# A change to a kernel

A Trainium2 kernel in Tile for eight cores. Each change is traced through the code before it is run; then its result is given, and at the end why.

## The inputs

From the reference program:

~~~python
D_MODEL = 2048
BATCH = 1
SEQ = 256
DEPTH = 1
CHUNK = 64
EPS = 1e-6
SSM_D_INNER = 2048
SSM_HEAD_DIM = 64
SSM_HEADS = SSM_D_INNER // SSM_HEAD_DIM
SSM_GROUPS = 4
SSM_HEADS_PER_GROUP = SSM_HEADS // SSM_GROUPS
SSM_STATE = 128
SSM_CONV = 4
SSD_CHUNK = 64
SSM_CONV_DIM = SSM_D_INNER + 2 * SSM_GROUPS * SSM_STATE
ATTN_HEADS = 16
ATTN_HEAD_DIM = 128
ATTN_D = ATTN_HEADS * ATTN_HEAD_DIM
IDX_HEADS = 16
IDX_HEAD_DIM = 64
TOPK_MAX = 256
ATTN_SCALE = ATTN_HEAD_DIM ** -0.5
IDX_SCALE = (IDX_HEAD_DIM ** -0.5) * (IDX_HEADS ** -0.5)
N_BRANCHES = 2
IN_SPLITS = (
    SSM_D_INNER,
    SSM_CONV_DIM,
    SSM_HEADS,
    ATTN_D,
    ATTN_D,
    ATTN_D,
    ATTN_D,
    IDX_HEADS * IDX_HEAD_DIM,
    IDX_HEAD_DIM,
    IDX_HEADS,
    N_BRANCHES * D_MODEL,
)
D_IN = sum(IN_SPLITS)
BRANCH_IN = SSM_D_INNER + ATTN_D
kernel_name = "hybrid_ssd_dsa_gated_block"
_drawn_inputs = setup_float32
def setup_float32(seed: int = 0) -> dict:
    key = jax.random.key(0)
    ks = jax.random.split(key, 14)
    f32 = jnp.float32
    x = jax.random.normal(ks[0], (BATCH, SEQ, D_MODEL), f32)
    w_in = jax.random.normal(ks[1], (DEPTH, D_MODEL, D_IN), f32) * D_MODEL ** -0.5
    conv_w = jax.random.normal(ks[2], (DEPTH, SSM_CONV, SSM_CONV_DIM), f32) * SSM_CONV ** -0.5
    conv_b = jax.random.normal(ks[3], (DEPTH, SSM_CONV_DIM), f32) * 0.02
    dt0 = jnp.exp(jax.random.uniform(ks[4], (DEPTH, SSM_HEADS), f32, np.log(1e-3), np.log(1e-1)))
    dt_bias = dt0 + jnp.log(-jnp.expm1(-dt0))
    a_log = jnp.log(jax.random.uniform(ks[5], (DEPTH, SSM_HEADS), f32, 1.0, 16.0))
    d_skip = 1.0 + 0.1 * jax.random.normal(ks[6], (DEPTH, SSM_HEADS), f32)
    gn_m = 1.0 + 0.02 * jax.random.normal(ks[7], (DEPTH, SSM_D_INNER), f32)
    gate_bias = 0.02 * jax.random.normal(ks[8], (DEPTH, N_BRANCHES * D_MODEL), f32)
    w_branch = jax.random.normal(ks[9], (DEPTH, BRANCH_IN, D_MODEL), f32) * (BRANCH_IN // N_BRANCHES) ** -0.5
    w_out = jax.random.normal(ks[10], (DEPTH, D_MODEL, D_MODEL), f32) * D_MODEL ** -0.5
    norm_in = 1.0 + 0.02 * jax.random.normal(ks[11], (DEPTH, D_MODEL), f32)
    norm_final = 1.0 + 0.02 * jax.random.normal(ks[12], (D_MODEL,), f32)
    return {"x": x, "w_in": w_in, "conv_w": conv_w, "conv_b": conv_b, "dt_bias": dt_bias,
            "a_log": a_log, "d_skip": d_skip, "gn_m": gn_m, "gate_bias": gate_bias,
            "w_branch": w_branch, "w_out": w_out, "norm_in": norm_in, "norm_final": norm_final}
def setup_float32(seed=0):
    import zlib
    import numpy as np
    out = dict(_drawn_inputs(seed))
    spreads = {}
    factors = {'conv_b': 13.696,
     'gn_m': 85.09,
     'gate_bias': 8.0,
     'norm_in': 3.484,
     'norm_final': 24.634,
     'd_skip': 49.142}
    for name, (base, spread) in spreads.items():
        noise = np.random.default_rng([zlib.crc32(name.encode()), seed]).standard_normal(out[name].shape)
        drawn = base * np.exp(spread * noise) if base else spread * noise
        out[name] = __import__('jax').numpy.asarray(drawn.astype(out[name].dtype))
    for name, factor in factors.items():
        out[name] = (out[name] * factor).astype(out[name].dtype)
    return out
def setup_inputs():
    return {k: jnp.asarray(v).astype(jnp.bfloat16) for k, v in setup_float32(0).items()}
~~~

## The kernel

This version passes the check below.

~~~python
from contextlib import ExitStack
import numpy as np
import ml_dtypes
from concourse import mybir, bass
from concourse.masks import make_identity
BF = mybir.dt.bfloat16
F32 = mybir.dt.float32
ALU = mybir.AluOpType
ACT = mybir.ActivationFunctionType
AX = mybir.AxisListType
GROUPS = [list(range(8))]
NEG = -1e30
ATTN_SCALE = 128 ** -0.5
SHARD = ("core_a", "core_b", "hbm")
C_Z, C_X, C_B, C_C, C_DT = 0, 2048, 4096, 4608, 5120
C_Q, C_K, C_V, C_GA = 5152, 7200, 9248, 11296
C_QI, C_KI, C_GM, C_GB = 13344, 14368, 14448, 16496
def input_shard_spec():
    return {
        "x": (None, None, SHARD),
        "norm_in": (None, SHARD),
        "w_branch": (None, None, SHARD),
        "w_out": (None, None, SHARD),
        "gn_m": (None, SHARD),
        "dt_bias": (None, SHARD),
        "a_log": (None, SHARD),
        "d_skip": (None, SHARD),
        "norm_final": (SHARD,),
    }
def _constants():
    parts = {}
    parts["r512"] = np.full((128, 1), 1 / 512)
    s, t = np.arange(128)[:, None], np.arange(128)[None, :]
    parts["tri"] = np.where(t < s, 0.0, 1.0)
    parts["negm"] = np.where(t < s, NEG, 0.0)
    parts["delta"] = np.zeros((128, 24))
    parts["delta"][np.arange(96), np.arange(96) % 24] = 1
    selh = np.zeros((128, 4, 128))
    for h in range(4):
        for base in (0, 4, 8):
            selh[base + h, h, :] = 1
    parts["selh"] = selh.reshape(128, 512)
    er = np.zeros((128, 4, 4, 24))
    for i in range(4):
        hh, g = divmod(i, 2)
        for r in range(4):
            er[2 * (4 * g + r) + hh, i, r, :] = 1
    parts["er"] = er.reshape(128, 384)
    offs, o = {}, 0
    for k, v in parts.items():
        offs[k] = (o, v.shape[1])
        o += v.shape[1]
    return np.concatenate(list(parts.values()), axis=1).astype(ml_dtypes.bfloat16), offs
def _visible():
    rows = []
    for r in range(8):
        for t in list(range(64 + 8 * r, 72 + 8 * r)) + list(range(128 + 16 * r, 144 + 16 * r)):
            rows.append(np.where(np.arange(256) < (t // 64 + 1) * 64, 0.0, NEG))
    return np.stack(rows).astype(ml_dtypes.bfloat16)
def kernel(tc, ins, outs):
    nc = tc.nc
    x, w_in = ins["x"], ins["w_in"]
    const_np, off = _constants()
    const_d = nc.inline_tensor(const_np, name="consts")
    vis_d = nc.inline_tensor(_visible(), name="vis")
    with ExitStack() as es:
        P = es.enter_context(tc.sbuf_pool(name="sb", bufs=1))
        W = es.enter_context(tc.sbuf_pool(name="wk", bufs=2))
        W8 = es.enter_context(tc.sbuf_pool(name="w8", bufs=9))
        PS = es.enter_context(tc.psum_pool(name="ps", bufs=6))
        PT = es.enter_context(tc.psum_pool(name="pt", bufs=2))
        def ps_tile(shape):
            return PS.tile([128, 512], F32, name="mm")[: shape[0], : shape[1]]
        def tpose(out_dtype):
            t = PT.tile([128, 512], F32, name="tp")[:]
            return t.bitcast(BF) if out_dtype == BF else t
        def w8():
            return W8.tile([128, 16, 256], BF, name="w8")
        qown = P.tile([128, 8, 24], BF, name="qown")
        bcA = P.tile([128, 8, 256], BF, name="bcA")
        bias0 = P.tile([128, 128], BF, name="bias0")
        bias1 = P.tile([128, 256], BF, name="bias1")
        ssall = P.tile([128, 8, 2], F32, name="ssall")
        ymA = [P.tile([128, 8, 256], BF, name=f"ymA{j}") for j in range(2)]
        yaA = P.tile([128, 8, 512], BF, name="yaA")
        mgA = [[P.tile([128, 8, 128], BF, name=f"mgA{t}{c}") for c in range(2)] for t in range(2)]
        finA = [P.tile([128, 8, 256], BF, name=f"finA{t}") for t in range(2)]
        xTs = [P.tile([128, 8, 256], BF, name=f"xT{j}") for j in range(2)]
        ssX = P.tile([128, 9, 2], F32, name="ssX")
        ssE = [P.tile([128, 17], F32, name=f"ssE{t}") for t in range(2)]
        ssA = [s[:, 0:16].rearrange("p (r o) -> p r o", o=2) for s in ssE]
        t1 = P.tile([128, 2, 2, 128], F32, name="t1")
        wrm = t1[:].rearrange("p a b c -> p (a b c)").bitcast(BF)[:, 0:512]
        nc.vector.memset(wrm, 0.0)
        ident = P.tile([128, 128], BF, name="ident")
        make_identity(nc, ident[:])
        ident = ident[:]
        nc.vector.memset(ssX[:, 8, :], 1e-6)
        for s in ssE:
            nc.vector.memset(s[:, 16:17], 1e-6)
        nc.vector.memset(bias0[0:64, 0:64], 0.0)
        nc.vector.memset(bias0[0:64, 64:128], NEG)
        wM = P.tile([128, 16, 112], BF, name="wM")
        shared = [*xTs, ssX, wM, qown, bcA, bias0, bias1, ssall, *ymA, yaA, *mgA[0], *mgA[1], *finA, *ssE]
        cc = es.enter_context(tc.collective(replica_groups=GROUPS, shared_outs=[s[:] for s in shared], sems=21))
        es.enter_context(tc.manual_schedule())
        def gather(k, *pairs, **pat):
            pat = pat or {"repeat": "R p f -> S p R f"}
            inc = sum(cc.remote_dma_broadcast_einops(dst, src, remote_sem=cc.sems[k], **pat) for dst, src in pairs)
            cc.wait_inc(cc.sems[k], inc, acquire=[dst for dst, _ in pairs])
        pw = PT.tile([128, 512], F32, name="tp")
        def warm_up(n):
            for _ in range(n):
                nc.tensor.matmul(pw[:], lhsT=wrm[:, 0:128], rhs=wrm, start=True, stop=True)
        xres = P.tile([128, 2, 256], BF, name="xres")
        gcol = P.tile([128, 2], BF, name="gcol")
        cst = P.tile([128, const_np.shape[1]], BF, name="cst")
        nc.scalar.dma_start(out=xres[:], in_=x[0].rearrange("(t p) d -> p t d", p=128))
        with nc.allow_non_contiguous_dma(reason="per-channel scalars"):
            nc.scalar.dma_start(out=gcol[:], in_=ins["norm_in"][0].rearrange("(k p) -> p k", p=128))
        pid = nc.sync.partition_id()
        warm = P.tile([128, 1], F32, name="warm")
        nc.scalar.activation(warm[:], t1[:, 0, 0, 0:1], ACT.Tanh)
        def C(name, rows=128):
            o, n = off[name]
            return cst[:rows, o:o + n]
        wv = w_in[0].rearrange("(k p) c -> p k c", p=128)
        queue = []
        def stream(out, in_, small=False, after=None):
            d = nc.sync.dma_start(out=out, in_=in_)
            if small:
                return
            if after is None and len(queue) >= 4:
                after = queue[-4]
            if after is not None:
                tc.add_manual_dep(d.ins, after.ins.name,
                                  mybir.DependencyInfo(mybir.DependencyClass.Sync, mybir.DependencyReason.DATA), reason="loads in flight")
            queue.append(d)
        def load_k(t, src, split):
            step = 16 // split
            for s in range(split):
                stream(t[:, s * step:(s + 1) * step, :], src[:, s * step:(s + 1) * step, :])
            return t
        def load_w(o):
            return load_k(w8(), wv[:, :, bass.ds(o, 256)], 4)
        wX = w8()
        by_parity = [slice(8 * i + j, 8 * i + j + 7, 2) for j in range(2) for i in range(2)]
        def load_wX(s, after=None):
            stream(wX[:, by_parity[s], :], wv[:, by_parity[s], bass.ds(pid * 256 + C_X, 256)], after=after)
        load_wX(0)
        load_wX(1)
        warm_up(4)
        gT = P.tile([128, 2], F32, name="gT")
        nc.vector.tensor_copy(gT[:], gcol[:])
        ssx = P.tile([128, 2], F32, name="ssx")
        junk = P.tile([128, 2, 256], BF, name="junk")
        turned = [ps_tile([128, 256]).bitcast(BF)[:, 0:256] for _ in range(2)]
        mine = [P.tile([128, 256], BF, name=f"xTm{j}") for j in range(2)]
        for j in range(2):
            for t in range(2):
                nc.tensor.transpose(turned[j][:, t * 128:(t + 1) * 128], xres[:, t, j * 128:(j + 1) * 128], ident)
        warm_up(5)
        nc.vector.tensor_scalar(mine[0][:], turned[0], gT[:, 0:1], None, ALU.mult)
        turn_odd = nc.scalar.activation(mine[1][:], turned[1], ACT.Copy, scale=gT[:, 1:2])
        for j in range(2):
            gather((18, 19)[j], (xTs[j][:], mine[j][:]))
        nc.scalar.activation(junk[:, 0, :], xres[:, 0, :], ACT.Square, scale=2048 ** -0.5, accum_out=ssx[:, 0:1])
        nc.vector.tensor_tensor_reduce(junk[:, 1, :], xres[:, 1, :], xres[:, 1, :], 1 / 2048, 0.0, ALU.mult, ALU.add, ssx[:, 1:2])
        gather(20, (ssX[:, 0:8, :], ssx[:]))
        load_wX(2, turn_odd)
        load_wX(3)
        wZ = load_w(pid * 256 + C_Z)
        wQ = load_w(pid * 256 + C_Q)
        wMl = P.tile([128, 2, 112], BF, name="wMl")
        stream(wMl[:, :, 0:80], wv[:, bass.ds(pid * 2, 2), C_KI:C_KI + 80], small=True)
        stream(wMl[:, :, 80:112], wv[:, bass.ds(pid * 2, 2), C_DT:C_DT + 32], small=True)
        wQI = load_k(P.tile([128, 16, 128], BF, name="wQI"), wv[:, :, bass.ds(pid * 128 + C_QI, 128)], 4)
        wBC = load_k(P.tile([128, 16, 128], BF, name="wBC"), wv[:, :, bass.ds((pid % 2) * 512 + (pid // 2) * 128 + C_B, 128)], 4)
        q = nc.gpsimd
        rows1 = P.tile([120, 128], BF, name="rows1")
        rows2 = P.tile([128, 128], BF, name="rows2")
        q.memset(rows2[:], 0.0)
        q.dma_start(out=rows1[0:96, :], in_=ins["conv_w"][0].rearrange("k (b p) -> (k b) p", p=128))
        q.dma_start(out=rows1[96:120, :], in_=ins["conv_b"][0].rearrange("(b p) -> b p", p=128))
        q.dma_start(out=rows2[0:32, :], in_=ins["gate_bias"][0].rearrange("(b p) -> b p", p=128))
        q.dma_start(out=rows2[32:34, :], in_=ins["gn_m"][0].rearrange("(k p) -> k p", p=128))
        hv = P.tile([128, 10], BF, name="hv")
        q.dma_start(out=hv[:, 0:4], in_=ins["dt_bias"][0].partition_broadcast(128))
        q.dma_start(out=hv[:, 4:8], in_=ins["a_log"][0].partition_broadcast(128))
        with nc.allow_non_contiguous_dma(reason="per-head scalars"):
            for h in range(2):
                q.dma_start(out=hv[64 * h:64 * h + 64, 8:10], in_=ins["d_skip"][0].rearrange("(j h) -> h j", h=2)[h].partition_broadcast(64))
        pidp = nc.gpsimd.partition_id()
        vis = P.tile([24, 256], BF, name="vis_sb")
        q.dma_start(out=vis[:], in_=vis_d[bass.ds(pidp * 24, 24), :])
        q.memset(cst[:, off["selh"][0]:], 0.0)
        ones = P.tile([128, 128], BF, name="ones")
        q.memset(ones[:], 1.0)
        mhalf = P.tile([128, 2], F32, name="mhalf")
        q.memset(mhalf[:], -0.5)
        u = P.tile([128, 3, 260], F32, name="u")
        q.memset(u[:, :, 0:4], 0.0)
        a3 = P.tile([128, 2, 128], BF, name="a3")
        wown = P.tile([128, 24], BF, name="wown")
        kT = P.tile([128, 2, 256], BF, name="kTi")
        selw = P.tile([128, 4, 128], BF, name="selw")
        rel = P.tile([128, 4, 256], BF, name="rel")
        for pad in (a3, wown, kT, selw, rel):
            q.memset(pad[:], 0.0)
        def rsqrt(out, total):
            nc.gpsimd.tensor_tensor(out, total, mhalf[:, :total.shape[1]], ALU.pow)
        low = off["selh"][0]
        stream(cst[:, 0:low], const_d[:, 0:low], small=True)
        stream(cst[0:16, low:], const_d[0:16, low:], small=True)
        wK = load_w(pid * 256 + C_K)
        wVv = load_w(pid * 256 + C_V)
        wGA = load_w(pid * 256 + C_GA)
        wG = [load_w(pid * 256 + C_GM)]
        rss = P.tile([128, 2], F32, name="rss")
        def xT(k, t0=0, t1=256):
            return xTs[k % 2][:, k // 2, t0:t1]
        def split2(cols, n):
            parts = P.tile([128, 2, 2], BF, name=f"{n}_s")
            nc.vector.tensor_copy(parts[:, 0, :], cols)
            nc.vector.tensor_tensor(parts[:, 1, :], cols, parts[:, 0, :], ALU.subtract)
            return parts
        def spread(parts):
            ps = ps_tile([128, 256])
            for t in range(2):
                for i in range(2):
                    nc.tensor.matmul(ps[:, t * 128:(t + 1) * 128], lhsT=parts[:, i, t:t + 1].to_broadcast([128, 128]), rhs=ident,
                                     start=i == 0, stop=i == 1)
            return ps
        def proj(w, c0, m, tok0=0, mid=None):
            ps = ps_tile([m, 256 - tok0])
            mid = {8: mid} if callable(mid) else mid or {}
            for k in range(16):
                if k in mid:
                    mid[k]()
                nc.tensor.matmul(ps, lhsT=w[:, k, c0:c0 + m], rhs=xT(k, tok0), start=k == 0, stop=k == 15)
            return ps
        def proj2(w, mids=(), order=range(16)):
            ps = [ps_tile([128, 256]) for _ in range(2)]
            for kq in range(4):
                if kq in mids:
                    mids[kq]()
                for c in range(2):
                    for i in range(4 * kq, 4 * kq + 4):
                        k = order[i]
                        nc.tensor.matmul(ps[c], lhsT=w[:, k, c * 128:(c + 1) * 128], rhs=xT(k), start=i == 0, stop=i == 15)
            return ps
        def normed_half(ps):
            half = W.tile([128, 256], F32, name="half")
            nc.vector.scalar_tensor_tensor(half[:], ps, 0.5, rb[:], ALU.mult, ALU.mult)
            return half
        def tanh(a):
            th = W.tile([128, 256], F32, name="th")
            nc.scalar.activation(th[:], a, ACT.Tanh)
            return th
        def silu_of(o, th, half):
            nc.vector.scalar_tensor_tensor(o[:], th[:], 1.0, half, ALU.add, ALU.mult)
        psX = proj2(wX, order=[*range(0, 16, 2), *range(1, 16, 2)])
        nc.vector.tensor_reduce(rss[:], ssX[:].rearrange("p r o -> p o r"), AX.X, ALU.add)
        rsqrt(rss[:], rss[:])
        wG.append(load_w(pid * 256 + C_GB))
        wbv = ins["w_branch"][0].rearrange("(k p) c -> p k c", p=128)
        wbr = [load_k(w8(), wbv[:, b * 16:(b + 1) * 16, :], 4) for b in range(2)]
        rsd = rss
        cw = P.tile([128, 4, 3], F32, name="cw")
        cbias = P.tile([128, 3], F32, name="cbias")
        rb = P.tile([128, 256], F32, name="rb")
        gbias = P.tile([128, 2, 2], F32, name="gbias")
        gn = P.tile([128, 2], F32, name="gn")
        hvf = P.tile([128, 10], F32, name="hvf")
        pidv = nc.vector.partition_id()
        def params():
            ps1 = tpose(BF)
            nc.tensor.transpose(ps1[:, 0:120], rows1[:], ident[0:120, 0:120])
            cwv = ps1[:, 0:96].rearrange("p (k b) -> p k b", b=24)
            nc.vector.tensor_scalar(cw[:, :, 0:2], cwv[:, :, bass.ds(pidv * 2, 2)], 0.5, None, ALU.mult)
            bcb = (pidv % 2) * 4 + pidv // 2 + 16
            nc.vector.tensor_scalar(cw[:, :, 2:3], cwv[:, :, bass.ds(bcb, 1)], 0.5, None, ALU.mult)
            nc.vector.tensor_scalar(cbias[:, 0:2], ps1[:, bass.ds(pidv * 2 + 96, 2)], 0.5, None, ALU.mult)
            nc.vector.tensor_scalar(cbias[:, 2:3], ps1[:, bass.ds(bcb + 96, 1)], 0.5, None, ALU.mult)
        rparts = split2(rss[:], "rsd")
        def rows():
            ps = spread(rparts)
            nc.vector.tensor_copy(rb[:], ps)
            ps2 = tpose(BF)
            nc.tensor.transpose(ps2[:, 0:128], rows2[:], ident)
            nc.vector.tensor_scalar(gbias[:], ps2[:, 0:32].rearrange("p (b c) -> p b c", c=16)[:, :, bass.ds(pidv * 2, 2)], 0.5, None, ALU.mult)
            nc.vector.tensor_copy(gn[:], ps2[:, 32:34])
            nc.vector.tensor_copy(hvf[:], hv[:])
        dtb, dcol = hvf[:, 0:4], hvf[:, 8:10]
        acc = [P.tile([128, 256], F32, name=f"acc{i}") for i in range(3)]
        cv = [P.tile([128, 256], BF, name=f"cv{i}") for i in range(3)]
        def conv_in(i, ps):
            nc.vector.tensor_tensor(u[:, i, 4:260], ps, rb[:], ALU.mult)
            nc.scalar.activation(acc[i][:], u[:, i, 4:260], ACT.Identity, scale=cw[:, 3, i:i + 1], bias=cbias[:, i:i + 1])
        def tap(i, k):
            nc.vector.scalar_tensor_tensor(acc[i][:], u[:, i, 1 + k:257 + k], cw[:, k, i:i + 1], acc[i][:], ALU.mult, ALU.add)
        psZ = proj2(wZ, mids={1: params, 2: rows})
        aneg = P.tile([128, 4], F32, name="aneg")
        nc.scalar.activation(aneg[:], hvf[:, 4:8], ACT.Exp)
        gather(14, (wM[:].rearrange("p (r k) c -> p r (k c)", k=2), wMl[:].rearrange("p k c -> p (k c)")))
        conv_in(0, psX[0])
        conv_in(1, psX[1])
        for k in range(3):
            for i in range(2):
                tap(i, k)
        thx = [tanh(acc[i][:]) for i in range(2)]
        for i in range(2):
            silu_of(cv[i], thx[i], acc[i][:])
        hz, thz = [], []
        for j in range(2):
            hz.append(normed_half(psZ[j]))
            thz.append(tanh(hz[j][:]))
        pida = nc.scalar.partition_id()
        def qk_drain(ps, sc, name):
            o = P.tile([128, 256], BF, name=name)
            nc.vector.scalar_tensor_tensor(o[:], ps, sc, rb[:], ALU.mult, ALU.mult)
            return o
        psQ = proj2(wQ)
        zs = [P.tile([128, 256], F32, name=f"zs{j}") for j in range(2)]
        for j in range(2):
            silu_of(zs[j], thz[j], hz[j][:])
        qT = [qk_drain(psQ[j], ATTN_SCALE, f"qT{j}") for j in range(2)]
        nc.vector.tensor_copy(wM[:, :, 80:84], wM[:, :, bass.ds(pidv * 4 + 80, 4)])
        psq = proj(wQI, 0, 128, 64)
        qall = P.tile([128, 8, 24], BF, name="qall")
        nc.scalar.copy(qall[:, :, 0:8], psq[:, 0:64].rearrange("p (s f) -> p s f", f=8))
        nc.scalar.copy(qall[:, :, 8:24], psq[:, 64:192].rearrange("p (s f) -> p s f", f=16))
        gather(0, (qown[:], qall[:]), rearrange="R p S f -> S p R f")
        psM = ps_tile([128, 256])
        kw = P.tile([128, 2, 80], BF, name="kw")
        dtx = P.tile([128, 2, 4], F32, name="dtx")
        for t in range(2):
            pm = psM[:, t * 128:t * 128 + 84]
            for k in range(16):
                nc.tensor.matmul(pm, lhsT=xT(k, t * 128, (t + 1) * 128), rhs=wM[:, k, 0:84], start=k == 0, stop=k == 15)
        for t in range(2):
            nc.vector.tensor_scalar(kw[:, t, :], psM[:, t * 128:t * 128 + 80], rsd[:, t:t + 1], None, ALU.mult)
        for t in range(2):
            nc.vector.scalar_tensor_tensor(dtx[:, t, :], psM[:, t * 128 + 80:t * 128 + 84], rsd[:, t:t + 1], dtb, ALU.mult, ALU.add)
        dte = P.tile([128, 2, 4], F32, name="dte")
        nc.scalar.activation(dte[:], dtx[:], ACT.Abs)
        nc.scalar.activation(dte[:], dte[:], ACT.Exp, scale=-1.0)
        def keys():
            pkw = tpose(BF)
            for t in range(2):
                nc.tensor.transpose(pkw[0:80, t * 128:(t + 1) * 128], kw[:, t, :], ident)
            nc.vector.tensor_copy(kT[0:64, 0, :], pkw[0:64, 0:256])
            nc.scalar.copy(kT[64:128, 1, :], pkw[0:64, 0:256])
            nc.scalar.copy(wown[0:16, 0:8], pkw[64:80, bass.ds(pida * 8 + 64, 8)])
            nc.scalar.copy(wown[0:16, 8:24], pkw[64:80, bass.ds(pida * 16 + 128, 16)])
        psB = proj(wBC, 0, 128, mid=keys)
        psw = tpose(F32)
        prel = []
        def scores():
            for i in range(4):
                nc.tensor.matmul(psw[0:96, i * 24:(i + 1) * 24], lhsT=C("er")[:, i * 96:(i + 1) * 96], rhs=wown[:], start=True, stop=True)
            for hh in range(2):
                ps = ps_tile([96, 512])
                for g in range(2):
                    nc.tensor.matmul(ps[:, g * 256:(g + 1) * 256], lhsT=qown[:, 4 * g:4 * g + 4, :].rearrange("p r t -> p (r t)"),
                                     rhs=kT[:, hh, :], start=True, stop=True)
                prel.append(ps.rearrange("p (g s) -> p g s", g=2))
        psK = [proj(wK, 0, 128, mid={6: scores})]
        conv_in(2, psB)
        nc.vector.tensor_tensor(selw[0:96, :, 0:24], psw[0:96, 0:96].rearrange("p (i t) -> p i t", t=24),
                                C("delta", 96).unsqueeze(1).to_broadcast([96, 4, 24]), ALU.mult)
        for k in range(3):
            tap(2, k)
        for hh in range(2):
            nc.scalar.activation(rel[0:96, 2 * hh:2 * hh + 2, :], prel[hh], ACT.Relu)
        thb = tanh(acc[2][:])
        psc = ps_tile([128, 256])
        for i in range(4):
            nc.tensor.matmul(psc, lhsT=selw[:, i, :], rhs=rel[:, i, :], start=i == 0, stop=i == 3)
        silu_of(cv[2], thb, acc[2][:])
        gather(1, (bcA[:], cv[2][:]))
        nc.scalar.activation(dte[:], dte[:], ACT.Ln, bias=1.0)
        nc.scalar.activation(warm[:], warm[:], ACT.Exp)
        work = [W.tile([24, 256], F32, name="work")]
        nc.vector.tensor_tensor(work[0][:], psc[0:24, :], vis[:], ALU.add)
        def top8(between=None):
            m8 = W.tile([24, 8], F32, name="m8")
            nc.vector.max(m8[:], work[0][:])
            if between:
                between()
            nxt = W.tile([24, 256], F32, name="work")
            nc.vector.match_replace(nxt[:], m8[:], work[0][:], -3e38)
            work[0] = nxt
        dt = P.tile([128, 2, 4], F32, name="dt")
        dta = P.tile([128, 2, 4], F32, name="dta")
        d3 = P.tile([128, 2, 3, 4], BF, name="d3")
        pac = tpose(F32)
        def acum():
            part = [d3[:, t].rearrange("p a h -> p (a h)") for t in range(2)]
            nc.tensor.matmul(pac[:, 0:12], lhsT=C("tri"), rhs=part[0], start=True, stop=True)
            nc.tensor.matmul(pac[:, 12:24], lhsT=C("tri"), rhs=part[1], start=True, stop=False)
            nc.tensor.matmul(pac[:, 12:24], lhsT=ones[:], rhs=part[0], start=False, stop=True)
        kkT = [qk_drain(psK[0], 1.0, "kT0")]
        nc.vector.scalar_tensor_tensor(dt[:], dtx[:], 0.0, dte[:], ALU.max, ALU.add)
        top8(lambda: nc.vector.scalar_tensor_tensor(dta[:], dt[:], -1.0, aneg[:].unsqueeze(1).to_broadcast([128, 2, 4]), ALU.mult, ALU.mult))
        nc.vector.tensor_copy(d3[:, :, 0, :], dta[:])
        top8(lambda: nc.vector.tensor_tensor(dta[:], dta[:], d3[:, :, 0, :], ALU.subtract))
        nc.vector.tensor_copy(d3[:, :, 1, :], dta[:])
        top8(lambda: nc.vector.tensor_tensor(d3[:, :, 2, :], dta[:], d3[:, :, 1, :], ALU.subtract))
        psK.append(proj(wK, 128, 128))
        vv = P.tile([128, 2, 256], BF, name="vv")
        def v_proj(t, at, mid):
            ps = ps_tile([128, 256])
            for k in range(16):
                if k == at:
                    mid()
                nc.tensor.matmul(ps, lhsT=xT(k, t * 128, (t + 1) * 128), rhs=wVv[:, k, :], start=k == 0, stop=k == 15)
            return ps
        psV = [v_proj(0, 13, acum)]
        av = a3[:, :, 0:12].rearrange("p t (a h) -> p t a h", h=4)
        ac = P.tile([128, 2, 4], F32, name="ac")
        nac = P.tile([128, 2, 4], F32, name="nac")
        nc.vector.tensor_reduce(ac[:], pac[:, 0:24].rearrange("p (t a h) -> p t h a", t=2, a=3), AX.X, ALU.add)
        kkT.append(qk_drain(psK[1], 1.0, "kT1"))
        nc.vector.tensor_copy(av[:, :, 0, :], ac[:])
        nc.vector.tensor_scalar(nac[:], ac[:], -1.0, None, ALU.mult)
        def second_part():
            nc.vector.tensor_copy(av[:, :, 1, :], ac[:])
            nc.vector.tensor_tensor(av[:, :, 2, :], ac[:], av[:, :, 1, :], ALU.subtract)
        nc.vector.tensor_tensor(ac[:], ac[:], av[:, :, 0, :], ALU.subtract)
        top8(second_part)
        top8()
        asp = P.tile([128, 256], BF, name="asp")
        xdt = P.tile([128, 2, 4, 64], BF, name="xdt")
        def turn():
            pas = tpose(BF)
            for t in range(2):
                nc.tensor.transpose(pas[:, t * 128:(t + 1) * 128], a3[:, t], ident)
            nc.vector.tensor_copy(asp[:], pas[:, 0:256])
            pst = tpose(BF)
            for t in range(2):
                for j in range(2):
                    nc.tensor.transpose(pst[:, t * 256 + j * 128:t * 256 + (j + 1) * 128], cv[j][:, t * 128:(t + 1) * 128], ident)
            top8()
            nc.vector.tensor_tensor(xdt[:], pst[:, 0:512].rearrange("p (t h e) -> p t h e", t=2, e=64),
                                    dt[:].unsqueeze(3).to_broadcast([128, 2, 4, 64]), ALU.mult)
        nc.scalar.activation(vv[:, 0, :], psV[0], ACT.Identity, scale=rsd[:, 0:1])
        psV.append(v_proj(1, 12, turn))
        top8()
        BC = P.tile([128, 2, 256], BF, name="BC")
        nc.scalar.copy(BC[:], bcA[:, bass.ds((pida // 2) * 2, 2), :])
        nc.scalar.activation(vv[:, 1, :], psV[1], ACT.Identity, scale=rsd[:, 1:2])
        pcb = ps_tile([128, 384])
        nc.tensor.matmul(pcb[:, 0:256], lhsT=BC[:, 0, 0:128], rhs=BC[:, 1, :], start=True, stop=True)
        nc.tensor.matmul(pcb[:, 256:384], lhsT=BC[:, 0, 128:256], rhs=BC[:, 1, 128:256], start=True, stop=True)
        cbs = P.tile([128, 384], F32, name="cbs")
        nc.scalar.copy(cbs[:], pcb)
        def decay(h):
            pd = ps_tile([128, 384])
            sel = C("selh")[:, h * 128:(h + 1) * 128]
            nc.tensor.matmul(pd[:, 0:256], lhsT=sel, rhs=asp[:], start=True, stop=False)
            nc.tensor.matmul(pd[:, 0:128], lhsT=ident, rhs=C("negm"), start=False, stop=True)
            nc.tensor.matmul(pd[:, 256:384], lhsT=sel, rhs=asp[:, 128:256], start=True, stop=False)
            nc.tensor.matmul(pd[:, 256:384], lhsT=ident, rhs=C("negm"), start=False, stop=True)
            dec = P.tile([128, 384], F32, name=f"dec{h}")
            nc.scalar.activation(dec[:, 0:256], pd[:, 0:256], ACT.Exp, bias=nac[:, 0, h:h + 1])
            nc.scalar.activation(dec[:, 256:384], pd[:, 256:384], ACT.Exp, bias=nac[:, 1, h:h + 1])
            return dec
        MT = []
        def weigh(dec, eng):
            m = P.tile([128, 384], BF, name=f"MT{len(MT)}")
            eng.tensor_tensor(m[:], dec[:], cbs[:], ALU.mult)
            MT.append(m)
        dec4 = [decay(h) for h in range(4)]
        for h in range(4):
            weigh(dec4[h], nc.vector if h % 2 else nc.gpsimd)
        top8()
        mb = P.tile([24, 256], BF, name="mb")
        nc.vector.tensor_scalar(mb[:], work[0][:], -2e38, NEG, ALU.is_gt, ALU.mult)
        gather(2, (bias0[64:128, :], mb[0:8, 0:128]), (bias1[:], mb[8:24, :]), repeat="R p f -> S (R p) f")
        yz, sq = [], []
        def ssd_out(j):
            py = ps_tile([128, 256])
            for hh in range(2):
                h = 2 * j + hh
                o = py[hh * 64:(hh + 1) * 64, :]
                nc.tensor.matmul(o, lhsT=xdt[:, 0, h, :], rhs=MT[h][:, 0:256], start=True, stop=False)
                nc.tensor.matmul(o[:, 128:256], lhsT=xdt[:, 1, h, :], rhs=MT[h][:, 256:384], start=False, stop=True)
            y = P.tile([128, 256], F32, name=f"yz{j}")
            nc.vector.scalar_tensor_tensor(y[:], cv[j][:], dcol[:, j:j + 1], py, ALU.mult, ALU.add)
            nc.vector.tensor_tensor(y[:], y[:], zs[j][:], ALU.mult)
            yz.append(y)
            s = P.tile([128, 256], BF, name=f"sq{j}")
            nc.scalar.activation(s[:], y[:], ACT.Square)
            sq.append(s)
        sg = [P.tile([128, 256], F32, name=f"sg{h}") for h in range(2)]
        psGA = proj(wGA, 0, 128)
        hg = normed_half(psGA)
        thg = tanh(hg[:])
        psGA = proj(wGA, 128, 128, mid={4: lambda: (ssd_out(0), ssd_out(1))})
        silu_of(sg[0], thg, hg[:])
        hg = normed_half(psGA)
        thg = tanh(hg[:])
        ya = P.tile([128, 512], BF, name="ya")
        ya_last = [None]
        def logits(h):
            pl, p, sm = [], [], []
            for t in range(2):
                n = 128 * (t + 1)
                pl.append(ps_tile([128, n]))
                nc.tensor.matmul(pl[t], lhsT=qT[h][:, t * 128:(t + 1) * 128], rhs=kkT[h][:, 0:n], start=True, stop=True)
            for t in range(2):
                n = 128 * (t + 1)
                nl = W.tile([128, 256], F32, name=f"nl{t}")
                nm = W.tile([128, 1], F32, name=f"nm{t}")
                nc.vector.tensor_tensor_reduce(nl[:, 0:n], pl[t], (bias0 if t == 0 else bias1)[:], -1.0, 3e38, ALU.add, ALU.min, nm[:])
                p.append(nl)
                sm.append(W.tile([128, 1], F32, name=f"sm{t}"))
                nc.scalar.activation(p[t][:, 0:n], nl[:, 0:n], ACT.Exp, bias=nm[:], scale=-1.0, accum_out=sm[t][:])
            return p, sm
        def softmax(p, sm):
            pn = []
            for t in range(2):
                n = 128 * (t + 1)
                rs = W.tile([128, 1], F32, name=f"rs{t}")
                nc.vector.reciprocal(rs[:], sm[t][:])
                pn.append(W.tile([128, 256], BF, name=f"pn{t}"))
                nc.vector.tensor_scalar(pn[t][:, 0:n], p[t][:, 0:n], rs[:], None, ALU.mult)
            return pn
        def transposed(pn):
            ptp = tpose(BF)
            for t in range(2):
                for s in range(t + 1):
                    c0 = 256 if s else t * 128
                    nc.tensor.transpose(ptp[:, c0:c0 + 128], pn[t][:, s * 128:(s + 1) * 128], ident)
            pT = W.tile([128, 384], BF, name="pT")
            nc.vector.tensor_copy(pT[:], ptp[:, 0:384])
            return pT
        def values(h, pT):
            po = ps_tile([128, 256])
            nc.tensor.matmul(po, lhsT=vv[:, 0, h * 128:(h + 1) * 128], rhs=pT[:, 0:256], start=True, stop=False)
            nc.tensor.matmul(po[:, 128:256], lhsT=vv[:, 1, h * 128:(h + 1) * 128], rhs=pT[:, 256:384], start=False, stop=True)
            ya_last[0] = nc.vector.tensor_tensor(ya[:, h * 256:(h + 1) * 256], po, sg[h][:], ALU.mult)
        tg = [P.tile([128, 2, 2, 128], F32, name=f"tg{b}") for b in range(2)]
        def gate_drain(b, c, ps):
            half = normed_half(ps)
            nc.scalar.activation(tg[b][:, :, c, :], half[:].rearrange("p (t n) -> p t n", t=2), ACT.Tanh, bias=gbias[:, b, c:c + 1])
        ssc = P.tile([128, 2], F32, name="ssc")
        def sums():
            pss = tpose(F32)
            for t in range(2):
                for j in range(2):
                    nc.tensor.matmul(pss[:, t:t + 1], lhsT=sq[j][:, t * 128:(t + 1) * 128], rhs=C("r512"), start=j == 0, stop=j == 1)
            nc.vector.tensor_copy(ssc[:], pss[:, 0:2])
            gather(3, (ssall[:], ssc[:]))
        psG = proj(wG[0], 0, 128, mid={10: sums})
        silu_of(sg[1], thg, hg[:])
        l0 = logits(0)
        l1 = logits(1)
        gss = P.tile([128, 2], F32, name="gss")
        g0 = (pidv // 2) * 2
        nc.vector.scalar_tensor_tensor(gss[:], ssall[:, bass.ds(g0, 1), :].rearrange("p o f -> p (o f)"), 1e-6,
                                       ssall[:, bass.ds(g0 + 1, 1), :].rearrange("p o f -> p (o f)"), ALU.add, ALU.add)
        rsqrt(gss[:], gss[:])
        gate_drain(0, 0, psG)
        pn0 = softmax(*l0)
        gparts = split2(gss[:], "grs")
        psG = proj(wG[0], 128, 128)
        pT, pn1 = [], []
        ym = P.tile([128, 512], BF, name="ym")
        def norm_m():
            pg = spread(gparts)
            for j in range(2):
                nc.vector.scalar_tensor_tensor(ym[:, j * 256:(j + 1) * 256], yz[j][:], gn[:, j:j + 1], pg, ALU.mult, ALU.mult)
                gather((4, 17)[j], (ymA[j][:], ym[:, j * 256:(j + 1) * 256]))
        psG01 = psG
        psG = proj(wG[1], 0, 128, mid={2: lambda: pT.append(transposed(pn0)), 4: norm_m,
                                            12: lambda: (pn1.extend(softmax(*l1)), values(0, pT[0]))})
        gate_drain(0, 1, psG01)
        pT1 = transposed(pn1)
        gate_drain(1, 0, psG)
        psG = proj(wG[1], 128, 128, mid=lambda: values(1, pT1))
        gather(5, (yaA[:], ya[:]))
        gate_drain(1, 1, psG)
        first = len(queue)
        wo = load_k(w8(), ins["w_out"][0].rearrange("(k p) c -> p k c", p=128), 4)
        nf_bc = P.tile([128, 256], BF, name="nf_bc")
        stream(nf_bc[:], ins["norm_final"][:].partition_broadcast(128))
        tc.add_manual_dep(queue[first].ins, ya_last[0].ins.name,
                          mybir.DependencyInfo(mybir.DependencyClass.Sync, mybir.DependencyReason.DATA), reason="gathers first")
        pm = [ps_tile([128, 256]) for _ in range(2)]
        for j in range(2):
            for c in range(2):
                for r in range(8):
                    nc.tensor.matmul(pm[c], lhsT=wbr[0][:, 2 * r + j, c * 128:(c + 1) * 128], rhs=ymA[j][:, r, :],
                                     start=j == 0 and r == 0, stop=j == 1 and r == 7)
        for c in range(2):
            nc.vector.scalar_tensor_tensor(t1[:, :, c, :], tg[0][:, :, c, :], 1.0, pm[c].rearrange("p (t n) -> p t n", t=2), ALU.add, ALU.mult)
        for t in range(2):
            for c in range(2):
                pc = ps_tile([128, 128])
                for k in range(16):
                    o = (k % 2) * 256 + t * 128
                    nc.tensor.matmul(pc, lhsT=wbr[1][:, k, c * 128:(c + 1) * 128], rhs=yaA[:, k // 2, o:o + 128], start=k == 0, stop=k == 15)
                t2 = W.tile([128, 128], F32, name="t2")
                nc.vector.scalar_tensor_tensor(t2[:], tg[1][:, t, c], 1.0, pc, ALU.add, ALU.mult)
                mg = P.tile([128, 128], BF, name=f"mg{t}{c}")
                nc.vector.tensor_tensor(mg[:], t1[:, t, c], t2[:], ALU.add)
                gather(6 + 2 * t + c, (mgA[t][c][:], mg[:]))
        def final_scale(t):
            tot = W.tile([128, 1], F32, name="tot")
            nc.vector.tensor_reduce(tot[:], ssE[t][:], AX.X, ALU.add)
            rf = W.tile([128, 1], F32, name="rf")
            rsqrt(rf[:], tot[:])
            return rf
        for t in range(2):
            po = [ps_tile([128, 128]) for _ in range(2)]
            def first(h):
                for r in range(8):
                    nc.tensor.matmul(po[h], lhsT=mgA[t][0][:, r, :], rhs=wo[:, 2 * r, h * 128:(h + 1) * 128], start=r == 0, stop=False)
            first(0)
            v = W.tile([128, 256], F32, name="half")
            sq2 = W.tile([128, 256], F32, name="th")
            ssf = P.tile([128, 2], F32, name=f"ssf{t}")
            for h in range(2):
                hs = slice(h * 128, (h + 1) * 128)
                if h == 1:
                    first(1)
                for r in range(8):
                    nc.tensor.matmul(po[h], lhsT=mgA[t][1][:, r, :], rhs=wo[:, 2 * r + 1, hs], start=False, stop=r == 7)
                nc.vector.scalar_tensor_tensor(v[:, hs], po[h], 0.5, xres[:, t, hs], ALU.mult, ALU.add)
                nc.scalar.activation(sq2[:, hs], v[:, hs], ACT.Square, scale=2048 ** -0.5, accum_out=ssf[:, h:h + 1])
                fin = P.tile([128, 128], BF, name=f"fin{t}{h}")
                nc.vector.tensor_tensor(fin[:], v[:, hs], nf_bc[:, hs], ALU.mult)
                if h == 0:
                    gather(10 + 2 * t, (finA[t][:, :, hs], fin[:]))
                    if t == 1:
                        rf = [final_scale(0)]
                else:
                    gather(15 + t, (ssA[t], ssf[:]))
                    gather(11 + 2 * t, (finA[t][:, :, hs], fin[:]))
        ob = [w8()[:, 0:8, :] for _ in range(2)]
        def scaled(t, i, eng):
            rs = slice(2 * i, 2 * i + 2)
            if eng is nc.scalar:
                eng.activation(ob[t][:, rs, :], finA[t][:, rs, :], ACT.Copy, scale=rf[t][:])
            else:
                eng.tensor_scalar(ob[t][:, rs, :], finA[t][:, rs, :], rf[t][:], None, ALU.mult)
        def store(t, i, n=1, eng=nc.sync):
            eng.dma_start(out=outs[0][0, t * 128:(t + 1) * 128, i * 512:(i + n) * 512],
                          in_=ob[t][:, 2 * i:2 * (i + n), :].rearrange("p r c -> p (r c)"))
        for i in range(2):
            scaled(0, i, nc.vector)
            store(0, i)
        rf.append(final_scale(1))
        for i in range(2, 4):
            scaled(0, i, nc.scalar)
        store(0, 2, 2, nc.scalar)
        for i in range(4):
            scaled(1, i, nc.vector)
            store(1, i, 1, nc.scalar if i % 2 else nc.sync)
~~~

## The check

Each version is built for the chip and then run in the instruction-level simulator with its race detector on. The run must end, and the outputs must be finite and agree with the reference within bounds. A version can fail by a data race, a semaphore race, a deadlock, NaN or inf, wrong values, a read of memory that it has not written, or a refusal by the build. The simulator fills memory that was never written with NaN and refuses most reads of bytes that still belong to an earlier tile. Tile gives a tile its slot at its first write; tiles of one tag take their slots in the order in which the code first writes them, while other ready work may be reordered; a deadlock over slots is found when the kernel is built. The race detector takes semaphore waits and drains, with what follows from them, as order. Queue order serves between TensorE's matmuls and transposes, except in the row-tile case below; on another engine it does not order a compute instruction's write after an earlier compute instruction's read, whatever the distance. It also counts as data races, when nothing orders them, two engines on one PSUM bank and 32-partition quadrant, reads included; two matmuls from different row tiles of one tiling mode into one bank and quadrant; and two Pool instructions in which different Q7 cores both read or both write the same 16 partitions, the cores being counted from each operand's start partition. A wait on an engine's compute instruction covers its earlier compute instructions. Most reads of SBUF or PSUM bytes last written under another tensor's name are refused, padding included.

## Change 1, to the kernel above

~~~diff
--- before.py
+++ after.py
@@ -115,6 +115,7 @@
         xres = P.tile([128, 2, 256], BF, name="xres")
         gcol = P.tile([128, 2], BF, name="gcol")
         cst = P.tile([128, const_np.shape[1]], BF, name="cst")
+        nc.vector.memset(cst[:, off["selh"][0]:], 0.0)
         nc.scalar.dma_start(out=xres[:], in_=x[0].rearrange("(t p) d -> p t d", p=128))
         with nc.allow_non_contiguous_dma(reason="per-channel scalars"):
             nc.scalar.dma_start(out=gcol[:], in_=ins["norm_in"][0].rearrange("(k p) -> p k", p=128))
@@ -143,12 +144,20 @@
             return t
         def load_w(o):
             return load_k(w8(), wv[:, :, bass.ds(o, 256)], 4)
-        wX = w8()
+        wX, wZ = w8(), w8()
         by_parity = [slice(8 * i + j, 8 * i + j + 7, 2) for j in range(2) for i in range(2)]
-        def load_wX(s, after=None):
-            stream(wX[:, by_parity[s], :], wv[:, by_parity[s], bass.ds(pid * 256 + C_X, 256)], after=after)
-        load_wX(0)
-        load_wX(1)
+        def load_part(w, o, s, after=None):
+            stream(w[:, by_parity[s], :], wv[:, by_parity[s], bass.ds(pid * 256 + o, 256)], after=after)
+        load_part(wX, C_X, 0)
+        load_part(wX, C_X, 1)
+        q = nc.gpsimd
+        rows1 = P.tile([120, 128], BF, name="rows1")
+        rows2 = P.tile([128, 128], BF, name="rows2")
+        q.memset(rows2[:], 0.0)
+        q.dma_start(out=rows1[0:96, :], in_=ins["conv_w"][0].rearrange("k (b p) -> (k b) p", p=128))
+        q.dma_start(out=rows1[96:120, :], in_=ins["conv_b"][0].rearrange("(b p) -> b p", p=128))
+        q.dma_start(out=rows2[0:32, :], in_=ins["gate_bias"][0].rearrange("(b p) -> b p", p=128))
+        q.dma_start(out=rows2[32:34, :], in_=ins["gn_m"][0].rearrange("(k p) -> k p", p=128))
         warm_up(4)
         gT = P.tile([128, 2], F32, name="gT")
         nc.vector.tensor_copy(gT[:], gcol[:])
@@ -160,30 +169,27 @@
             for t in range(2):
                 nc.tensor.transpose(turned[j][:, t * 128:(t + 1) * 128], xres[:, t, j * 128:(j + 1) * 128], ident)
         warm_up(5)
-        nc.vector.tensor_scalar(mine[0][:], turned[0], gT[:, 0:1], None, ALU.mult)
-        turn_odd = nc.scalar.activation(mine[1][:], turned[1], ACT.Copy, scale=gT[:, 1:2])
-        for j in range(2):
-            gather((18, 19)[j], (xTs[j][:], mine[j][:]))
+        even = nc.vector.tensor_scalar(mine[0][:], turned[0], gT[:, 0:1], None, ALU.mult)
+        gather(18, (xTs[0][:], mine[0][:]))
         nc.scalar.activation(junk[:, 0, :], xres[:, 0, :], ACT.Square, scale=2048 ** -0.5, accum_out=ssx[:, 0:1])
         nc.vector.tensor_tensor_reduce(junk[:, 1, :], xres[:, 1, :], xres[:, 1, :], 1 / 2048, 0.0, ALU.mult, ALU.add, ssx[:, 1:2])
         gather(20, (ssX[:, 0:8, :], ssx[:]))
-        load_wX(2, turn_odd)
-        load_wX(3)
-        wZ = load_w(pid * 256 + C_Z)
+        odd = nc.scalar.activation(mine[1][:], turned[1], ACT.Copy, scale=gT[:, 1:2])
+        tc.add_manual_dep(odd.ins, queue[1].ins.name,
+                          mybir.DependencyInfo(mybir.DependencyClass.Sync, mybir.DependencyReason.DATA), reason="the odd blocks queue last")
+        gather(19, (xTs[1][:], mine[1][:]))
+        load_part(wZ, C_Z, 0, even)
+        load_part(wZ, C_Z, 1)
+        load_part(wX, C_X, 2)
+        load_part(wX, C_X, 3, odd)
+        load_part(wZ, C_Z, 2)
+        load_part(wZ, C_Z, 3)
         wQ = load_w(pid * 256 + C_Q)
         wMl = P.tile([128, 2, 112], BF, name="wMl")
         stream(wMl[:, :, 0:80], wv[:, bass.ds(pid * 2, 2), C_KI:C_KI + 80], small=True)
         stream(wMl[:, :, 80:112], wv[:, bass.ds(pid * 2, 2), C_DT:C_DT + 32], small=True)
         wQI = load_k(P.tile([128, 16, 128], BF, name="wQI"), wv[:, :, bass.ds(pid * 128 + C_QI, 128)], 4)
         wBC = load_k(P.tile([128, 16, 128], BF, name="wBC"), wv[:, :, bass.ds((pid % 2) * 512 + (pid // 2) * 128 + C_B, 128)], 4)
-        q = nc.gpsimd
-        rows1 = P.tile([120, 128], BF, name="rows1")
-        rows2 = P.tile([128, 128], BF, name="rows2")
-        q.memset(rows2[:], 0.0)
-        q.dma_start(out=rows1[0:96, :], in_=ins["conv_w"][0].rearrange("k (b p) -> (k b) p", p=128))
-        q.dma_start(out=rows1[96:120, :], in_=ins["conv_b"][0].rearrange("(b p) -> b p", p=128))
-        q.dma_start(out=rows2[0:32, :], in_=ins["gate_bias"][0].rearrange("(b p) -> b p", p=128))
-        q.dma_start(out=rows2[32:34, :], in_=ins["gn_m"][0].rearrange("(k p) -> k p", p=128))
         hv = P.tile([128, 10], BF, name="hv")
         q.dma_start(out=hv[:, 0:4], in_=ins["dt_bias"][0].partition_broadcast(128))
         q.dma_start(out=hv[:, 4:8], in_=ins["a_log"][0].partition_broadcast(128))
@@ -193,7 +199,6 @@
         pidp = nc.gpsimd.partition_id()
         vis = P.tile([24, 256], BF, name="vis_sb")
         q.dma_start(out=vis[:], in_=vis_d[bass.ds(pidp * 24, 24), :])
-        q.memset(cst[:, off["selh"][0]:], 0.0)
         ones = P.tile([128, 128], BF, name="ones")
         q.memset(ones[:], 1.0)
         mhalf = P.tile([128, 2], F32, name="mhalf")
@@ -205,8 +210,6 @@
         kT = P.tile([128, 2, 256], BF, name="kTi")
         selw = P.tile([128, 4, 128], BF, name="selw")
         rel = P.tile([128, 4, 256], BF, name="rel")
-        for pad in (a3, wown, kT, selw, rel):
-            q.memset(pad[:], 0.0)
         def rsqrt(out, total):
             nc.gpsimd.tensor_tensor(out, total, mhalf[:, :total.shape[1]], ALU.pow)
         low = off["selh"][0]
@@ -239,15 +242,19 @@
                     mid[k]()
                 nc.tensor.matmul(ps, lhsT=w[:, k, c0:c0 + m], rhs=xT(k, tok0), start=k == 0, stop=k == 15)
             return ps
-        def proj2(w, mids=(), order=range(16)):
+        def half2(ps, w, parity):
+            for i in range(2):
+                for c in range(2):
+                    for k in range(8 * i + parity, 8 * i + parity + 7, 2):
+                        nc.tensor.matmul(ps[c], lhsT=w[:, k, c * 128:(c + 1) * 128], rhs=xT(k), start=k == 0, stop=k == 15)
+        def proj2(w, mids=()):
             ps = [ps_tile([128, 256]) for _ in range(2)]
             for kq in range(4):
                 if kq in mids:
                     mids[kq]()
                 for c in range(2):
-                    for i in range(4 * kq, 4 * kq + 4):
-                        k = order[i]
-                        nc.tensor.matmul(ps[c], lhsT=w[:, k, c * 128:(c + 1) * 128], rhs=xT(k), start=i == 0, stop=i == 15)
+                    for k in range(4 * kq, 4 * kq + 4):
+                        nc.tensor.matmul(ps[c], lhsT=w[:, k, c * 128:(c + 1) * 128], rhs=xT(k), start=k == 0, stop=k == 15)
             return ps
         def normed_half(ps):
             half = W.tile([128, 256], F32, name="half")
@@ -259,9 +266,15 @@
             return th
         def silu_of(o, th, half):
             nc.vector.scalar_tensor_tensor(o[:], th[:], 1.0, half, ALU.add, ALU.mult)
-        psX = proj2(wX, order=[*range(0, 16, 2), *range(1, 16, 2)])
+        psX = [ps_tile([128, 256]) for _ in range(2)]
+        psZ = [ps_tile([128, 256]) for _ in range(2)]
+        half2(psX, wX, 0)
+        half2(psZ, wZ, 0)
+        half2(psX, wX, 1)
         nc.vector.tensor_reduce(rss[:], ssX[:].rearrange("p r o -> p o r"), AX.X, ALU.add)
         rsqrt(rss[:], rss[:])
+        for pad in (a3, wown, kT, selw, rel):
+            q.memset(pad[:], 0.0)
         wG.append(load_w(pid * 256 + C_GB))
         wbv = ins["w_branch"][0].rearrange("(k p) c -> p k c", p=128)
         wbr = [load_k(w8(), wbv[:, b * 16:(b + 1) * 16, :], 4) for b in range(2)]
@@ -299,7 +312,9 @@
             nc.scalar.activation(acc[i][:], u[:, i, 4:260], ACT.Identity, scale=cw[:, 3, i:i + 1], bias=cbias[:, i:i + 1])
         def tap(i, k):
             nc.vector.scalar_tensor_tensor(acc[i][:], u[:, i, 1 + k:257 + k], cw[:, k, i:i + 1], acc[i][:], ALU.mult, ALU.add)
-        psZ = proj2(wZ, mids={1: params, 2: rows})
+        params()
+        rows()
+        half2(psZ, wZ, 1)
         aneg = P.tile([128, 4], F32, name="aneg")
         nc.scalar.activation(aneg[:], hvf[:, 4:8], ACT.Exp)
         gather(14, (wM[:].rearrange("p (r k) c -> p r (k c)", k=2), wMl[:].rearrange("p k c -> p (k c)")))
~~~

### Trace

**Step 1. The hunks in order.**
- Hunk 1: adds `nc.vector.memset(cst[:, off["selh"][0]:], 0.0)` beside the tile `cst`, replacing a Pool memset.
- Hunk 2: takes `wX, wZ` together from tag `w8`; `load_wX` becomes `load_part(w, o, s, after)`; five Pool instructions on `rows1` and `rows2` move up.
- Hunk 3: gathers run 18, 20, 19. The ACT turn into `mine[1]` follows the Square and gains a manual dependency on `queue[1]`. Loads become X0, X1, Z0, Z1, X2, X3, Z2, Z3.
- Hunks 4 and 5: remove the old `rows`, `cst` and `pad` memset places.
- Hunk 6: adds `half2`; `proj2` loses `order`.
- Hunk 7: psX and psZ are both open; the pads are cleared after `rsqrt`.
- Hunk 8: `params()` and `rows()` run between the two halves of psX/psZ work and `half2(psZ, wZ, 1)`.

**Step 2. The `cst` memset.** The column widths are r512 1, tri 128, negm 128, delta 24, so `selh` starts at 281. The tile has 281 + 512 + 384 = 1177 columns. The memset covers 281..1176 on 128 partitions. Its start is 562 bytes into the row, a multiple of the bf16 size, as "Operand start alignment" in the Trainium skill's SBUF page requires. The later writers are `cst[:, 0:low]`, disjoint from it, and `cst[0:16, low:]`, which overlaps and is traced later on the SP queue. Tile sees the same-tile write after write and makes the DMA wait for VectorE. Do rows above 15 lose data? `selh` fills rows 0..11. `er` fills rows `2 * (4 * g + r) + hh`, at most 2·7+1 = 15. Nothing is lost.

**Step 3. The slices.** `by_parity` is [0:7:2], [8:15:2], [1:8:2], [9:16:2]. Parts 0 and 1 give k = 0,2,4,6 and 8,10,12,14; parts 2 and 3 give the odd blocks. Four parts fill all 16 blocks of each weight. The columns are `pid * 256 + 2048` for wX and `pid * 256 + 0` for wZ, as before.

**Step 4. Load chain on SP.** X0 and X1 have no predecessor. Z0 waits for `even`. Z1 sees `len(queue)` 3, so it takes no dependency. X2 sees length 4 and waits for `queue[-4]` = X0. X3 waits for `odd`. Z2 (length 6) waits for Z0, and Z3 for Z1. Can SP stall for ever?
- `even` needs `turned[0]` and `gT`. These come from PE transposes of `xres` and from `gcol`, both loaded by ACT's own DMAs. No SP load is in that chain.
- `odd` needs `turned[1]`, `gT` and, through `tc.add_manual_dep(odd.ins, queue[1].ins.name, ...)`, the load X1. The list then holds exactly X0 and X1, so the index is valid. The argument order matches `stream`, where the first named instruction waits for the second. X1 stands ahead of Z0 on SP and depends on nothing that follows.

The chain X1 → odd → X3 is acyclic.

**Step 5. ACT and DVE order.** ACT has the warm Tanh, Square into `junk[:, 0]`, then `odd`. The Square reads only `xres`, and `gather(20)` needs `ssx` from the Square and the DVE reduce. Neither needs `odd`. DVE has gT, `even`, then the reduce into `junk[:, 1]`. Is `mine[1]` read before it is written? `gather(19, ...)` is traced after `odd`, so the true dependency is recorded.

**Step 6. Gather order.** Semaphores 18, 20 and 19 remain one per gather, each with its own increment sum and its own acquired destination. All eight cores run the same order, and what gathers 18, 20 and 19 send is local data. The code of `wait_inc` is not printed, so the engine it blocks is not known. If it blocks at each call, core r's wait on 20 needs peers' sends of 20, which follow their sends of 18 and their waits on 18. The wait on 19 needs peers' `odd`, which needs only their local X1. Neither reading closes a cycle.

**Step 7. `half2` by hand.** For psX parity 0, i=0: c=0 takes k = 0,2,4,6 with start at k=0, and c=1 takes the same. i=1 takes 8,10,12,14 for each c. Parity 1 takes 1,3,5,7 and then 9,11,13,15, with stop at 15. Each output has 16 products, one start and one stop. `xT(k)` reads `xTs[k % 2]`, so the even half reads only gather 18's destination and the odd half gather 19's.

**Step 8. Open accumulation groups.** Four groups are open at once. Does one start clear another's bits? The Trainium skill's PSUM page says a first matmul clears the whole 2 KiB bank on the quadrants it writes. `ps_tile` always takes a [128, 512] F32 tile, which is a full bank. With bufs=6, turned takes slots 0,1, psX 2,3 and psZ 4,5. `spread` inside `rows()` takes the seventh tile, slot 0, released by `even`. psZ is still live until `normed_half`, so its banks cannot be reused. The next pair, psQ, takes slot 1 after `odd` and slot 0 after the copy into `rb`. Those matmuls are issued after `half2(psZ, wZ, 1)`, and the copy into `rb` reads `spread`'s result in `rows`, whose matmuls come earlier on PE. No slot cycle.

**Step 9. `params` and `rows` inputs.** `rows1` is written on 0:96 and 96:120, the full 120 rows transposed. `rows2` gets its memset and then two DMAs. `hv` is loaded before. `rparts` comes from `rss`, from `ssX` (gather 20 and the memset of column 8). The tag `tp` has `pw` and two successors in two slots. `pw`'s last use is `warm_up(5)`, long before, so the second tpose gets its bank.

**Step 10. Tag `w8`.** The order is wX, wZ, wQ, wK, wVv, wGA, wG0, wG1, wbr0: nine. wbr1 is the tenth and needs wX free, whose readers end in `half2(psX, wX, 1)`. wo needs wZ, last read in `half2(psZ, wZ, 1)`. wbr1's loads block SP until psX finishes. psX needs X0..X3 and gathers 18 and 19, all fed by SP entries ahead of them. `rows()` inputs also avoid SP's later entries, and wM's source `wMl` was streamed earlier.

**Step 11. Pads cleared late.** The memsets of a3, wown, kT, selw and rel follow `rsqrt` on Pool. The first data writers are `keys`, the `selw` product, the Relu and `av`, all traced later, with reads after them. Tile orders ACT and DVE writes after Pool's. Pool blocked on `rsqrt` waits for gather 20, already sent. Are Q7 core shares crossed? Every pad and `rss` starts at partition 0 with 128 partitions, so each core keeps its own 16. `mhalf` and `ones` are still filled before `rsqrt`.

**Step 12. Leftovers.** `load_wX`, `turn_odd` and `order` have no remaining use in the printed code. `first = len(queue)` still indexes the load that follows.

**Step 13. Weighing.** No fault was followed to a failure. The riskiest access is psZ held half accumulated while `rows()` opens another group. It is closed by `PS.tile([128, 512], F32, name="mm")` with six slots, which gives that group `turned[0]`'s bank. The second risk, a cycle through `odd` and X1, is closed by X1's place ahead of every load that waits. What remains is the unseen gather machinery under its new order. The forecast is a pass.

Verdict before the run: it passes the check (chance of passing: 89 in 100).

### Result

The version passed the check.

## Why change 1 passed

A near version produced NaN or inf:

~~~text
concourse.bass_interp.WorkerFailure: Worker process crashed during simulation: 1 (exit code 1), 2 (exit code 1), 3 (exit code 1), 5 (exit code 1), 6 (exit code 1), 7 (exit code 1), 8 (exit code 1)
Worker 1 raised bass_rust.NonfiniteError: dt.float32@mm_727_set:[[512, 128], [1, 256]]_acted has 6109 nonfinite elements, 18.6431884765625%
(The other workers' errors are in this exception's `raised`, and on stderr.)
~~~

From that version to this one:

~~~diff
--- before.py
+++ after.py
@@ -116,4 +116,5 @@
         gcol = P.tile([128, 2], BF, name="gcol")
         cst = P.tile([128, const_np.shape[1]], BF, name="cst")
+        nc.vector.memset(cst[:, off["selh"][0]:], 0.0)
         nc.scalar.dma_start(out=xres[:], in_=x[0].rearrange("(t p) d -> p t d", p=128))
         with nc.allow_non_contiguous_dma(reason="per-channel scalars"):
@@ -273,5 +274,4 @@
         nc.vector.tensor_reduce(rss[:], ssX[:].rearrange("p r o -> p o r"), AX.X, ALU.add)
         rsqrt(rss[:], rss[:])
-        q.memset(cst[:, off["selh"][0]:], 0.0)
         for pad in (a3, wown, kT, selw, rel):
             q.memset(pad[:], 0.0)
~~~

The fragile place is the zero fill of `cst`. It covers all 128 partitions from column 281, where `selh` and `er` begin, while `stream(cst[0:16, low:], const_d[0:16, low:], small=True)` later loads rows 0 to 15 of the same columns. Tile orders two overlapping writes of one tile as the code writes them. The fill is therefore right only if its line precedes that `stream`. In this version `nc.vector.memset(cst[:, off["selh"][0]:], 0.0)` stands directly after the tile is made, so the load lands last.

The near version placed `q.memset(cst[:, off["selh"][0]:], 0.0)` after `rsqrt(rss[:], rss[:])`, behind the load. The order was kept and the message names no race, but the fill erased both constants. In `decay`, a zero `sel` contributes nothing to `pd`. Only `negm` and the bias `nac`, minus a negative running sum, remain. Exp of a large positive value overflows where no mask stands.

The message's 6109 of 128 × 256 elements is 18.64%. Its step of 512 and its 256 columns fit the Exp over `pd[:, 0:256]`, which is likely the reader named. That the two versions differ only in this fill pins the cause. The ordering rule is Tile's write-after-write tracking, and the overwritten columns are in the code.

On a chip. No chip run of this version is shown, and a pass in the simulator leaves that open.

The trace in hindsight. The forecast was right. Step 2 decided it: it saw the overlap with `cst[0:16, low:]`, put the load after the fill, and counted rows 0 to 15 correctly. Step 13 ranked a PSUM bank and the `odd` chain as the main risks, not this fill.

Step 1 is false in "Hunks 4 and 5: remove the old `rows`": the old `rows1` and `rows2` block is removed in hunk 3. Step 10 is loose in "all fed by SP entries": gather 18's data come from ACT's loads of `xres` and `gcol`, as step 4 says, and its conclusion stands. The queue and column counts hold on recount.

Step 6 left open whether `wait_inc` blocks. By default it executes nothing, and later accesses of the acquired buffers wait, so its blocking case does not arise. Step 11's "Pool blocked on `rsqrt` waits for gather 20" stands through the read of `ssX`.

To carry over. When a zero fill is moved in a Tile kernel and a load writes part of the same tile, check that the fill's line still precedes the load's. Dependency tracking keeps whichever order is written and will erase the data without any race.
